# A change to a kernel

A Trainium2 kernel in raw Bass. Each change is traced through the code before it is run; then its result is given, and at the end why.

## The inputs

From the reference program:

~~~python
D_MODEL = 1024
BATCH = 1
SEQ = 256
DEPTH = 2
N_A = DEPTH // 2
N_B = DEPTH - N_A
HEAD_DIM = 64
MIX_WIDTH = D_MODEL
MEM_HEADS = 4
MEM_WIDTH = MEM_HEADS * HEAD_DIM
MEM_LEN = 256
CONV_CH = MIX_WIDTH - MEM_WIDTH
CONV_K = 3
NSA_HEADS = CONV_CH // HEAD_DIM
NSA_KV_GROUPS = 2
NSA_HPG = NSA_HEADS // NSA_KV_GROUPS
N_BRANCH = 3
NSA_Q_WIDTH = NSA_HEADS * HEAD_DIM
NSA_GATE_WIDTH = NSA_HEADS * N_BRANCH
CMP_LEN = 32
CMP_STRIDE = 16
CMP_HIDDEN = 256
SEL_BLOCK = 64
SEL_TOPK = 16
N_LOCAL_SEL = 2
WINDOW = 512
Q_BLOCK = 128
REL_BUCKETS = 32
REL_MAX_DIST = 1024
FF_DIM = 4 * D_MODEL
EPS = 1e-6
NEG = -1e30
FORCE_SCORE = 1e4
DEPTH_2 = 1
CHUNK = 64
NORM_EPS = 1e-6
RWKV_HEAD = 64
RWKV_WIDTH = D_MODEL
RWKV_HEADS = RWKV_WIDTH // RWKV_HEAD
DECAY_LORA = 64
AAA_LORA = 64
GATE_LORA = 128
RWKV_GN_EPS = 64e-5
RWKV_SPLITS = (RWKV_WIDTH, 2 * RWKV_WIDTH, 3 * RWKV_WIDTH, 3 * RWKV_WIDTH + DECAY_LORA, 3 * RWKV_WIDTH + DECAY_LORA + AAA_LORA)
SSD_WIDTH = 2 * D_MODEL
def setup_inputs(seed=0):
    out = dict(first_inputs(seed))
    for name, value in second_inputs(seed + 1).items():
        if name != "x":
            out[name + "_2"] = value
    return out
def setup_inputs(seed=0):
    import zlib
    import numpy as np
    out = dict(_drawn_inputs(seed))
    spreads = {}
    factors = {'b_q_gain': 5.214,
     'k_gain': 3.906,
     'mem_norm': 4.303,
     'mem_q_gain': 8.0,
     'mem_k_gain': 4.683,
     'b_gate_2': 3.558,
     'rwkv_w_decay_2': 4.713,
     'rwkv_k_k_2': 8.729,
     'rwkv_ln_g_2': 5.847,
     'rwkv_ln_b_2': 8.0,
     'ssd_norm_g_2': 3.428,
     'b_router_group_2': 38.469,
     'b_router_expert_2': 42.945,
     'cmp_pos': 2.811,
     'rwkv_r_k_2': 4.353,
     'ffn_norm_g_2': 4.361}
    for name, (base, spread) in spreads.items():
        noise = np.random.default_rng([zlib.crc32(name.encode()), seed]).standard_normal(out[name].shape)
        drawn = base * np.exp(spread * noise) if base else spread * noise
        out[name] = jnp.asarray(drawn.astype(out[name].dtype))
    for name, factor in factors.items():
        out[name] = (out[name] * factor).astype(out[name].dtype)
    return out
~~~

## The kernel

This version passes the check below. Parts that the changes do not touch are left out, as marked.

~~~python
from contextlib import ExitStack, contextmanager
import numpy as np
import concourse.bass as bass
from concourse import mybir
F32 = mybir.dt.float32
F32R = mybir.dt.float32r
BF16 = mybir.dt.bfloat16
I32 = mybir.dt.int32
ALU = mybir.AluOpType
ACT = mybir.ActivationFunctionType
AX = mybir.AxisListType
P = 128
S = 256
# ... lines 14 to 16 left out
HD = 64
# ... lines 18 to 29 left out
NC = S // CMP_S - 1
# ... lines 31 to 36 left out
CH = S // CT
R_COLS = 3 * RW + 2 * LORA + P
SW = 2048
SH = SW // HD
SG = 4
# ... lines 42 to 46 left out
RING = 4
SLOTS = 64
FAR = 1024.0
UC = 512
# ... lines 51 to 114 left out
        _, kc, cols = self.src[n]
# ... lines 116 to 121 left out
        before = [u for u in range(n - RING, -1, -RING) if self.src[u] is not None][:1]
        assert not before or before[0] < end
        if before and before[0] in self.done:
# ... lines 125 to 127 left out
    def prefetch(self, sp, end, ahead=0):
# ... lines 129 to 132 left out
def program(nc, a, out, at, dumps=()):
    with ExitStack() as ctx:
# ... lines 135 to 157 left out
        ps = ctx.enter_context(nc.psum_tensor("ps", [P, 8, 512], F32))
# ... lines 159 to 163 left out
        def c_(name):
            lo, hi = at[name]
            return const[:, lo:hi]
        ident = c_("ident")
# ... lines 168 to 173 left out
                    def _(sp):
                        sp.dma_start(dd, t[tuple(slice(None) for _ in t.shape)]).then_inc(ds, 16)
                        sp.wait_ge(ds, 16)
# ... lines 177 to 188 left out
        def mlp_units(layer):
            v = []
            for j in range(FF // UC):
                v.append(kxn(a["w_up"][layer], 0, D, j * UC, UC))
                v.append(kxn(a["w_down"][layer], j * UC, UC, 0, D))
# ... lines 194 to 221 left out
        for e in range(NE):
# ... lines 223 to 228 stand in the diff
            loaded = sem(name + "_loaded")
            n_banks = 8
            bank = lambda j: ps[:, j % n_banks]
            nth = [sum(on_vector(i) == on_vector(j) for i in range(j + 1)) for j in range(n_jobs)]
            with meeting() as block:
                @block.tensor
                def _(pe):
                    for j in range(n_jobs):
                        if j >= n_banks:
                            b = j - n_banks
                            pe.wait_ge(free_v if on_vector(b) else free_a, nth[b])
                        produce(pe, j, bank(j)).then_inc(full, 1)
                    for u, j in dict(uses).items():
                        stream.done[u] = (full, j + 1)
                @block.vector
                def _(dve):
                    chain = Chain(dve, chain_v)
                    for j in range(n_jobs):
                        if on_vector(j):
                            dve.wait_ge(full, j + 1)
                            consume(dve, j, bank(j), chain, True).then_inc(free_v, 1)
                @block.scalar
                def _(act):
                    chain = Chain(act, chain_a)
                    for j in range(n_jobs):
                        if not on_vector(j):
                            act.wait_ge(full, j + 1)
                            consume(act, j, bank(j), chain, False).then_inc(free_a, 1)
                @block.sync
                def _(sp):
                    for dst, src in loads:
                        sp.dma_start(dst, src).then_inc(loaded, 16)
                    if uses:
                        stream.prefetch(sp, max(dict(uses)) + 1, ahead)
# ... lines 263 to 269 stand in the diff
            followed, next_hi = sem(name + "_followed"), sem(name + "_next_hi")
            half_chunks = KD // 2
            n_banks = 8
            bank = lambda j: ps[:, j % n_banks]
            nth = lambda j: sum(on_vector(i) == on_vector(j) for i in range(j + 1))
            n_pieces = 2 * len(units)
            groups = sorted({first + h * half_chunks for _, first, _ in units for h in range(2)})
            whole = [], []
            n_full = n_used = 0
            for _, _, products in units:
# ... lines 280 to 283 left out
                n_full += len(done)
                n_used += not done
                whole[1].append((full, n_full) if done else (used, n_used))
            with ExitStack() as on:
# ... lines 288 to 292 left out
                def piece(n):
                    u = units[n // 2][0]
# ... lines 295 to 302 left out
                def programme(split_w, split_h, empty, later=None, split_next=None):
# ... lines 304 to 311 left out
                    for n in range(len(units)):
# ... lines 313 to 315 left out
                        if early and n == len(units) - 1:
# ... lines 317 to 325 left out
                with meeting() as block:
                    if on_pool:
                        @block.gpsimd
                        def _(pool):
# ... lines 330 to 335 stand in the diff
                                for step, (job, kind, c0, width, t, first, last) in \
                                        [(s, p) for s in steps(2 * n + half) for p in products]:
# ... lines 338 to 342 left out
                                    if half == 0 and first and job >= n_banks:
                                        b = job - n_banks
                                        pe.wait_ge(free_v if on_vector(b) else free_a, nth(b))
# ... lines 346 to 357 left out
                                    if last and half == 1:
# ... lines 359 to 364 stand in the diff
                        def split_w(n, s):
                            u = units[n // 2][0]
# ... lines 367 to 374 left out
                        def empty(j):
                            if not on_vector(j):
                                act.wait_ge(full, j + 1)
                                consume(act, j, bank(j), chain, False).then_inc(free_a, 1)
                            if act_then:
                                act.wait_ge(free_v, nth(j))
                                act_then(act, j).then_inc(followed, 1)
                        def split_next():
                            w, raw, u = early
# ... lines 384 to 388 left out
                    def _(dve):
# ... lines 390 to 400 left out
                        def empty(j):
                            if on_vector(j):
                                dve.wait_ge(full, j + 1)
                                consume(dve, j, bank(j), chain, True).then_inc(free_v, 1)
                        def later(j):
                            dve.wait_ge(followed, j + 1)
                            dve_then(dve, j, chain)
                        def split_next():
                            w, raw, u = early
# ... lines 410 to 412 left out
                        programme(split_w, split_h, empty, later if dve_then else None, split_next)
                    @block.sync
                    def _(sp):
                        for dst, source in loads:
                            sp.dma_start(dst, source).then_inc(loaded, 16)
                        for n, (u, _, _) in enumerate(units):
                            stream.done[u] = (w_lo, 2 * (n + 1) + 2)
                        stream.prefetch(sp, units[-1][0] + 1, ahead)
                        if loads:
                            sp.wait_ge(loaded, 16 * len(loads))
# ... lines 423 to 474 left out
        for name, _, n in gain_rows:
# ... lines 476 to 479 left out
        def gain(name, i=0, n=HD):
            lo = g_at[name][0] + i
            return gains[:, lo:lo + n]
# ... lines 483 to 491 left out
        def opening(mem, rows, table, hb, kn, kv, sq, st):
# ... lines 493 to 506 left out
            on_pool = [r for r in row_list if r[0]]
            x_banks = [4, 5, 6, 7, 0, 1, 2, 3]
            keys = lambda l: kv[:, l, :, 0:MW]
            with meeting() as block:
# ... lines 511 to 642 left out
                def _(pe):
# ... lines 644 to 665 left out
                    pe.wait_ge(rows_landed, 16 * len(on_pool))
# ... lines 667 to 669 left out
                    pe.matmul(ps[0:NH, 6, :], table[0:NBK + 1, :], c_("hot")[0:NBK + 1, :],
# ... lines 671 to 691 left out
        def norm(name, src, outs, scaled=None, sync=None):
            with ExitStack() as on:
# ... lines 694 to 701 left out
                with meeting() as block:
# ... lines 703 to 718 left out
                    def _(dve):
# ... lines 720 to 726 left out
                        for c in range(KD):
# ... lines 728 to 731 left out
                            for n, (gname, g0, (hi, lo)) in enumerate(in_parts):
                                dve.wait_ge(led, c * len(in_parts) + n + 1)
                                dve.scalar_tensor_tensor(lo[:, c, :], ps[:, c, 0:S], col(gname, g0 + c),
# ... lines 735 to 740 stand in the diff
                            pe.transpose(ps[:, c, 0:P], scaled[:, 0, c * P:(c + 1) * P], ident)
                        pe.wait_ge(scaled_a, 1)
                        for c in range(KD):
                            pe.transpose(ps[:, c, P:S], scaled[:, 1, c * P:(c + 1) * P], ident).then_inc(turned, 1)
                    @block.gpsimd
                    def _(pool):
                        pool.wait_ge(squares, NT)
                        pool.tensor_scalar(stat[:, 0, :], stat[:, 0, :], EPS, None, ALU.add).then_inc(squares, 1)
                        pool.wait_ge(squares, NT + 1)
                        pool.tensor_tensor(stat[:, 1, :], stat[:, 0, :], c_("minus_half")[:, 0:NT], ALU.pow)\
                            .then_inc(rooted, 1)
                    @block.sync
# ... lines 753 to 761 stand in the diff
                        act.activation(sq, src, ACT.Square, scale=HD ** -0.5 / k).then_inc(sums, 1)
                    for n, (dst, src, sq, st, g, k) in enumerate(items):
                        act.wait_ge(means, 2 * n + 2)
                        act.activation(st[:, 1], st[:, 0], ACT.Sqrt).then_inc(roots, 1)
                @block.vector
                def _(dve):
                    for n, (dst, src, sq, st, g, k) in enumerate(items):
# ... lines 769 to 772 left out
                    for dst, src in copies:
                        dve.tensor_copy(dst, src)
                    at = 0
                    for n, (dst, src, sq, st, g, k) in enumerate(items):
# ... lines 777 to 788 left out
        def attention(name, items, cat, cT=None):
            n = len(items)
# ... lines 791 to 794 left out
            for i, it in enumerate(items):
# ... lines 796 to 798 left out
            small = any(it["kind"] == "c" for it in items)
            deep = 3
            with ExitStack() as on:
# ... lines 802 to 815 left out
                def segments(buf, i):
                    it = items[i]
                    return buf[:, i % deep, 0:2 * it["per"]]
                def packed(i):
                    it = items[i]
                    return probs[:, i % deep, 0:2 * it["per"] * it["keys"]]
                with meeting() as block:
                    @block.tensor
                    def _(pe):
                        def scores(i):
                            it = items[i]
                            if i >= 2:
                                if items[i - 2]["kind"] == "mem":
# ... lines 829 to 834 left out
                        def turn(i):
                            it = items[i]
# ... lines 837 to 847 left out
                        def values(i):
                            it = items[i]
# ... lines 850 to 856 left out
                                p_t = cT[:, it["t"], b * P:(b + 1) * P] if where == "c" else pT[:, i % 2, b * P:(b + 1) * P]
                                mm = pe.matmul(dst, v, p_t, start=begin, stop=end)
# ... lines 859 to 867 stand in the diff
                                values(i - 1)
                    @block.vector
                    def _(dve):
                        chain = Chain(dve, chain_sem)
                        def maxima(i):
                            it = items[i]
# ... lines 874 to 904 left out
                        def scale(i):
                            it = items[i]
# ... lines 907 to 922 left out
                        def take(i):
                            it = items[i]
# ... lines 925 to 988 left out
        def add_projection(name, u0, src, early=None):
# ... lines 990 to 1010 left out
                def _(pe):
                    for c in range(chunks):
                        if c >= 8:
                            pe.wait_ge(left, c - 7)
                        for t in range(NT):
                            mm = pe.transpose(ps[:, c % 8, t * P:(t + 1) * P], src[:, t, c * P:(c + 1) * P], ident)
                        mm.then_inc(turned, 1)
                @block.scalar
                def _(act):
                    for c in range(chunks):
                        act.wait_ge(turned, c + 1)
                        act.activation(pair[0][:, c, :], ps[:, c % 8, 0:S], ACT.Copy, scale=scale(c) if scale else 1.0)\
                            .then_inc(led, 1)
                @block.vector
                def _(dve):
                    for c in range(chunks):
                        dve.wait_ge(led, c + 1)
                        dve.scalar_tensor_tensor(pair[1][:, c, :], ps[:, c % 8, 0:S], scale(c) if scale else 1.0,
                                                 pair[0][:, c, :].bitcast(F32), ALU.mult, ALU.subtract)\
                            .then_inc(left, 1)
        def close_sums(pe, closed=None):
            nought = c_("noughts").bitcast(BF16)
# ... lines 1033 to 1037 left out
        def mlp(layer, h_both, w_first):
# ... lines 1039 to 1047 left out
            ups, rest, rect, squared, hid_hi, hid_lo, downs, closed, w_hi, w_lo = \
                (sem(f"mlp{layer}_{s}") for s in ("ups", "rest", "summed", "squared", "hid_hi", "hid_lo", "downs",
# ... lines 1050 to 1052 left out
            with ExitStack() as on:
# ... lines 1054 to 1068 left out
                with meeting() as block:
                    @block.tensor
                    def _(pe):
                        nought = c_("noughts").bitcast(BF16)
# ... lines 1073 to 1107 left out
                    def _(act):
# ... lines 1109 to 1131 left out
                        act.activation(begun[:, 0:1], c_("noughts")[0:1, 0:1], ACT.Copy).then_inc(w_hi, 2)
# ... lines 1133 to 1140 left out
                    def _(dve):
# ... lines 1142 to 1161 left out
                        dve.tensor_copy(begun[:, 1:2], c_("noughts")[0:1, 0:1]).then_inc(w_lo, 2)
# ... lines 1163 to 1175 left out
                    def _(sp):
                        stream.prefetch(sp, u0)
                        with sp.Fori(0, trips - 1) as i:
                            for n in range(RING):
                                sp.wait_ge(w_lo, i * (body * pieces) + 2 * (n + 1))
                                sp.dma_start(stream.view(u0 + n), (up_v, down_v)[n % 2][i + 1, n // 2])\
                                    .then_inc(stream.sems[n], 16)
                        for n in range(RING):
                            stream.done[u0 + n_units - RING + n] = (w_lo, (trips - 1) * body * pieces + 2 * (n + 1))
                        stream.issued = u0 + n_units
                        stream.prefetch(sp, u0 + n_units)
        def conv_layer(kn, first):
            with ExitStack() as on:
# ... lines 1189 to 1203 left out
                units = [(u0 + n, 0, products[4 * n:4 * n + 4]) for n in range(5)]
# ... lines 1205 to 1213 left out
                def query_norm(dve, t, chain):
# ... lines 1215 to 1218 left out
                    g = gain("mem_q_gain").unsqueeze(1).broadcast_to(shape)
# ... lines 1220 to 1232 left out
                def query_roots(pool, taken, nth):
                    for t in range(NT):
                        pool.wait_ge(taken, nth(q_job + t))
                        pool.tensor_scalar(st[:, 0, t], st[:, 0, t], 1.0, EPS * HD, ALU.mult, ALU.add)\
                            .then_inc(q_added, 1)
                        pool.wait_ge(q_added, t + 1)
# ... lines 1239 to 1245 stand in the diff
                        src = (qn[:, t], kn[:, 1, t])[of]
# ... lines 1247 to 1252 left out
                early = mlp_first(0, first)
                add_projection("out0", unit["out0"], cat, early)
                return early[0]
        def memory_queries(layer, q, qT):
            with ExitStack() as on:
                qn = sb("mq_n", [P, NT, MW], on=on)
# ... lines 1259 to 1265 stand in the diff
            return dict(
                kind="mem", t=t, per=2, keys=M, factors=[], taker="scalar",
                scores=[(a_, k * M, M, qT[rows(a_), k, t * P:(t + 1) * P], mem_kT[rows(a_), layer, k, :])
                        for k in range(2) for a_ in range(2)],
                values=[(chunk0 + k, a_, mem_v[:, layer, kt, (2 * k + a_) * HD:(2 * k + a_ + 1) * HD],
# ... lines 1271 to 1278 left out
        def shared_kv(sh, hkv):
            with ExitStack() as on2:
# ... lines 1281 to 1303 left out
                    return copy(eng, vector, kv[:, t, second * 2 * P:(second + 1) * 2 * P], bank[:, 0:2 * P])
                stage("kv", 2 + 2 * NT, produce, consume, on_vector=lambda j: j < 2 or j % 2 == 0,
# ... lines 1306 to 1311 stand in the diff
                            for g in range(G):
                                for part in range(2):
                                    src = pair[:, i, g, part * CMP_S:part * CMP_S + NC * CMP_S]\
                                        .rearrange("p (c l two) -> p l c two", c=NC, two=2)[:, :, :, 0]
                                    pos = col("cmp_pos", i * CMP_L // 2 + part * half, half)
                                    dve.tensor_tensor(flat[:, i, part * half:(part + 1) * half, g * NC:(g + 1) * NC],
                                                      src, pos.unsqueeze(2).broadcast_to([P, half, NC]), ALU.add)
# ... lines 1319 to 1326 left out
                stage("cmp1", 2, mlp1, lambda eng, j, bank, chain, vector:
                      eng.activation(hidden[:, j, :], bank[0:G * NC, 0:CMP_H], ACT.Gelu_apprx_tanh),
                      on_vector=lambda j: False, uses={u1: 0, u1 + 1: 1})
# ... lines 1330 to 1355 left out
                stage("cmp2", 2, mlp2, take2, on_vector=lambda j: True)
                sq = sb("kn_sq", [P, 3, NT, G, HD], on=on2)
                st = sb("kn_st", [P, 3, 2, NT, G], on=on2)
                items = [([cdup[:, :, w].unsqueeze(1) for w in range(2)], kc[:, :, :, :], sq[0:NC, 2, 0:1],
                          st[0:NC, 2, :, 0:1], gain("k_gain", 0)[0:NC, :], 1.0)]
                for b in range(2):
                    src = heads(kv[:, :, 2 * b * P:(2 * b + 1) * P])
                    items.append(([dup[:, b, :, :, w] for w in range(2)], src, sq[:, b], st[:, b],
                                  gain("k_gain", (1 + b) * HD), 1.0))
                head_norm("kn", items, copies=[(sh["v"][b][:, :, :], kv[:, :, (2 * n + 1) * P:(2 * n + 2) * P])
# ... lines 1366 to 1384 left out
        def nsa_layer(sh, first):
            with ExitStack() as on:
# ... lines 1387 to 1426 left out
                items = []
# ... lines 1428 to 1466 left out
                early = mlp_first(1, first)
                add_projection("out1", unit["out1"], cat, early)
                return early[0]
        def rwkv(by_a):
            with ExitStack() as on:
# ... lines 1472 to 1477 left out
                with ExitStack() as on2:
# ... lines 1479 to 1488 left out
                    split_stage("rwkv_in", feature_products(u0, n_ch), consume, hT, on_vector=lambda j: True,
# ... lines 1490 to 1508 left out
                with meeting() as block:
                    @block.tensor
                    def _(pe):
                        for n in range(CH):
                            for c in range(RC):
                                for hp in range(2):
                                    mm = pe.matmul(ps[rows(hp), n, c * CT:(c + 1) * CT], y_of[rows(hp), n, c, :],
                                                   c_("ident64")[rows(hp), :], start=True, stop=True)
                            mm.then_inc(turned, 1)
                    @block.scalar
                    def _(act):
                        for n in range(CH):
                            act.wait_ge(turned, n + 1)
                            act.activation(pair[0][:, :, n * CT:(n + 1) * CT],
                                           ps[:, n].rearrange("p (c s) -> p c s", c=RC), ACT.Copy).then_inc(led, 1)
                    @block.vector
                    def _(dve):
                        for n in range(CH):
                            dve.wait_ge(led, n + 1)
                            part = slice(n * CT, (n + 1) * CT)
                            dve.tensor_tensor(pair[1][:, :, part], ps[:, n].rearrange("p (c s) -> p c s", c=RC),
                                              pair[0][:, :, part].bitcast(F32), ALU.subtract)
                project("up_rwkv", unit["up_rwkv"], None, by_a, pair=pair)
        def rwkv_prepare(on, lora, r, k, v, w_da, w_g, qr, bh, kh, kk, carry, bonus, gate):
# ... lines 1533 to 1548 left out
            ident64 = c_("ident64")
# ... lines 1550 to 1552 left out
            units = lambda z, h: z[:, h * half * CH:(h + 1) * half * CH, :]
            wide = lambda v, n: v.unsqueeze(2).broadcast_to([P, n, S])
            chunks = lambda z, h: part(z, h).rearrange("p c (n s) -> p (c n) s", n=CH)
# ... lines 1556 to 1569 stand in the diff
                            mm = pe.matmul(ps[:, 4, t * RH + 2 * c:t * RH + 2 * c + 2], tmp[:, c, t * P:(t + 1) * P],
                                           c_("headsel"), start=True, stop=True)
                    mm.then_inc(lengths, 1)
                    pe.wait_ge(up_out, 2 * RC)
                    for n in range(CH):
                        for c in range(RC):
                            for hp in range(2):
# ... lines 1577 to 1582 stand in the diff
                            for t in range(NT):
                                lo = (c % 2) * S + t * P
# ... lines 1585 to 1602 left out
                def _(act):
# ... lines 1604 to 1618 left out
                    for h in range(2):
                        s_ = units(sums, h)
                        q_, r_ = units(qr, h)[:, :, 0:CT], units(qr, h)[:, :, CT:]
# ... lines 1622 to 1637 left out
                def _(dve):
# ... lines 1639 to 1642 left out
                    for c in range(RC):
                        dve.wait_ge(up_out, 2 * c + 1)
                        last = dve.tensor_tensor_scan(sums[:, c * CH:(c + 1) * CH, :].rearrange("p n s -> p (n s)"),
                                                      c_("restart"), dec[:, c, :], 0.0, ALU.mult, ALU.add)
# ... lines 1647 to 1681 left out
                def _(pool):
                    chain = Chain(pool, chain_p)
                    chain(pool.tensor_scalar(keep[:, :], col("k_a", 0, RC), -1.0, 1.0, ALU.mult, ALU.add))
                    for c in range(RC):
                        pool.wait_ge(up_out, 2 * c + 2)
                        last = pool.tensor_scalar(kh[:, c, :], aa[:, c, :], col("k_a", c), keep[:, c:c + 1],
                                                  ALU.mult, ALU.add)
                    last.then_inc(khat, 1)
        def rwkv_chunks(on, v, r, k, gate, bonus, qr, bh, kh, kk, carry):
# ... lines 1691 to 1792 left out
                def _(pe):
                    for n, (g, p, s) in enumerate(order):
                        if s >= 0:
                            pe.wait_ge(taken, n - 1)
                            products(pe, g, p, s).then_inc(made, 1)
# ... lines 1798 to 1856 left out
            with meeting() as block:
                @block.tensor
                def _(pe):
                    for n in range(CH):
                        for s in range(3):
                            for p in range(2):
                                if s == 2:
                                    pe.wait_ge(seq_taken, at_step[(n, 1, p)])
                                if (n, s, p) in at_step:
                                    if before(n, s, p):
                                        pe.wait_ge(seq_taken, before(n, s, p))
                                    sequence(pe, n, s, p).then_inc(seq_made, 1)
                        for p in range(2):
# ... lines 1870 to 1875 stand in the diff
                    wide = lambda z: z.unsqueeze(2).broadcast_to([P, RC, HD])
                    def step(n, s, p):
# ... lines 1878 to 1933 left out
        def ssd(keep):
            HG = SH // SG
            GW = SW // SG
            with ExitStack() as on:
# ... lines 1938 to 1941 left out
                with ExitStack() as on2:
                    dts = sb("ssd_dt", [SH, 6, S], on=on2)
                    xT = sb("ssd_xT", [P, SW // P, S], on=on2)
                    nx, nb = SW // P, 2 * SG
                    n_raw = 3
                    raws = sb("ssd_raw", [P, n_raw, S], on=on2)
                    part = lambda j: xT[:, j, :] if j < nx else bc[:, j - nx, :]
                    chunk_bank = lambda j: ps[:, (j // 2) % 6, (j % 2) * S:(j % 2 + 1) * S]
                    full, raw_out, tapped, tap_chain, opened, x_turned, xs_out = \
                        (sem("xbc_" + s) for s in ("full", "raw_out", "tapped", "tap_chain", "opened", "x_turned", "xs_out"))
# ... lines 1952 to 1962 left out
                    with meeting() as block:
                        @block.tensor
                        def _(pe):
# ... lines 1966 to 1980 left out
                            def turn_x(i4):
                                pe.wait_ge(opened, 4 * i4 + 4)
                                for t in range(NT):
                                    if i4:
                                        pe.wait_ge(xs_out, 2 * i4 + t - 1)
# ... lines 1986 to 1991 left out
                            for n in range(6):
                                unit_products(n)
                                if 1 <= n <= nx // 4:
                                    turn_x(n - 1)
                            pe.wait_ge(dt_made, 1)
                            pe.wait_ge(xs_out, nx // 2 - 1)
                            for i, src in enumerate((z_, u_)):
                                for t in range(NT):
# ... lines 2000 to 2005 stand in the diff
                                if n < 2:
# ... lines 2007 to 2016 left out
                            def first_tap(j):
# ... lines 2018 to 2020 left out
                                act.activation(part(j), chunk_bank(j), ACT.Identity, bias=col("ssd_conv_b", j),
                                               scale=col("ssd_conv_w", 3 * (nx + nb) + j))
# ... lines 2023 to 2027 left out
                            def take_x(i4):
                                for t in range(NT):
                                    act.wait_ge(x_turned, 2 * i4 + t + 1)
                                    act.activation(xs[:, t, i4 * 512:(i4 + 1) * 512], ps[:, 6 + t], ACT.Copy)\
                                        .then_inc(xs_out, 1)
# ... lines 2033 to 2039 left out
                            for n in range(6):
# ... lines 2041 to 2047 left out
                                if 2 <= n <= nx // 4 + 1:
# ... lines 2049 to 2113 left out
                        def _(sp):
                            stream.done[ud] = (dt_full, 1)
                            for n in range(6):
                                stream.done[u0 + n] = (w_lo, 2 * (n + 1) + 1)
                            stream.prefetch(sp, u0 + 3)
                            sp.wait_ge(dt_made, 1)
                            sp.dma_start(acs_row, u_).then_inc(row_out, 16)
                            stream.prefetch(sp, u0 + 6)
                            sp.wait_ge(row_out, 16)
# ... lines 2123 to 2145 left out
                incl = c_("strict_incl")[:, P:]
                per_head = lambda z: z.rearrange("p (h d) -> p h d", d=HD)
                wide = lambda z: z.unsqueeze(2).broadcast_to([P, HG, HD])
                with meeting() as block:
                    @block.sync
                    def _(sp):
                        for q in range(2 * SG):
                            if q >= 2:
                                sp.wait_ge(segs, (q - 1) * HH)
                            sp.dma_start(acs[:, q % 2, :, :], bass.AP(acs_row.tensor, q * HH * S, [[0, P], [1, HH * S]])
                                         .rearrange("p (h s) -> p h s", h=HH)).then_inc((rows_in, rows_in2)[q % 2], 16)
                        for g in range(SG):
                            stream.done[uz + g] = (z_made, NT * (g + 1))
                        stream.prefetch(sp, uz + SG)
                    @block.tensor
                    def _(pe):
# ... lines 2162 to 2172 left out
                        for g in range(SG):
# ... lines 2174 to 2179 stand in the diff
                            if g >= 2:
# ... lines 2181 to 2248 left out
                    def _(pool):
                        for g in range(SG):
                            pool.wait_ge(means, g + 1)
                            pool.tensor_tensor(st[:, 1, g], st[:, 0, g], c_("minus_half")[:, 0:NT], ALU.pow)\
                                .then_inc(roots, 1)
                    @block.vector
                    def _(dve):
# ... lines 2256 to 2272 left out
                        def weigh(h):
# ... lines 2274 to 2315 left out
                        for h in range(SH):
# ... lines 2317 to 2321 left out
                            weigh(h)
# ... lines 2323 to 2341 left out
        def project(name, u0, src, dst, parts=1, pair=None, depth=3, loads=()):
            units = [(u0 + half * parts + r, r * KD, [(half * NT + t, "token", 0, UC, t, r == 0, r == parts - 1)
                                                      for t in range(NT)])
                     for half in range(2) for r in range(parts)]
            split_stage(name, units, lambda eng, j, bank, chain, vector:
                        copy(eng, vector, dst[:, j % NT, (j // NT) * UC:(j // NT + 1) * UC], bank),
                        src, pair=pair, depth=depth, loads=loads)
        def merge(by_a, by_b, bias, gates):
            with ExitStack() as on:
# ... lines 2351 to 2353 left out
                def weigh(dve, j, chain):
# ... lines 2355 to 2359 left out
                        dve.tensor_tensor(part(by_a), part(by_a), src, ALU.add)
                split_stage("gate", token_products(ug, 4), lambda eng, j, bank, chain, vector:
# ... lines 2362 to 2368 stand in the diff
                add_projection("out2", unit["out2"], mT)
        NR = NG + NE
# ... lines 2371 to 2380 left out
        def router(flag, scaled, h_tok, rank, wr, gate_parts, eye, rows, stored):
            with ExitStack() as on:
# ... lines 2383 to 2405 left out
                before = c_("strict_incl")[:, 0:P]
                with meeting() as block:
                    @block.tensor
                    def _(pe):
# ... lines 2410 to 2412 left out
                        nought = c_("noughts").bitcast(BF16)
                        for b in range(4, 8):
                            pe.matmul(ps[:, b], nought[:, 0:P], nought[:, 0:UC], start=True, stop=False)
                        pe.wait_ge(feature_out, 1)
# ... lines 2417 to 2422 stand in the diff
                        pe.matmul(ps[:, 2, NE:2 * NE], before, flat(mask, 1), start=False, stop=True)\
# ... lines 2424 to 2429 left out
                        pe.matmul(ps[0:1, 0, S:S + 1], c_("ones")[:, 0:1], late_any[:, :], start=True,
# ... lines 2431 to 2445 left out
                    def _(dve):
# ... lines 2447 to 2464 left out
                        first_max(gsel[:, :, :], gl, s1[:, 0, :], c_("desc4"), shape4, None, s1[:, 1, :])
# ... lines 2466 to 2479 left out
                        first_max(one[:, 0], pr[:, :, :], s1[:, 0, :], c_("desc8"), shape8, None, s1[:, 1, :])
                        chain(dve.tensor_scalar(t8[:, :, :], one[:, 0], -2.0, None, ALU.mult))
                        chain(dve.tensor_tensor(left[:, :, :], pr[:, :, :], t8[:, :, :], ALU.add))
                        first_max(one[:, 1], left[:, :, :], s1[:, 2, :], c_("desc8"), shape8, None, s1[:, 1, :])
# ... lines 2484 to 2528 left out
                    def _(sp):
                        sp.wait_ge(taken, 1)
                        sp.dma_start(gate_row, rows[:, :]).then_inc(stored, 16)
# ... lines 2532 to 2540 left out
        def experts_stage(h_tok, rank_col, more, landed_more, gate_parts, eye, rows_stored, final_row, final_landed):
# ... lines 2542 to 2547 left out
            with ExitStack() as on:
# ... lines 2549 to 2579 left out
                with meeting() as block:
# ... lines 2581 to 2641 left out
                    def _(act):
# ... lines 2643 to 2650 left out
                        act.activation(y_hi[:, :], c_("noughts"), ACT.Copy).then_inc(y_out, 1)
# ... lines 2652 to 2657 left out
                    def _(dve):
# ... lines 2659 to 2692 left out
                        dve.tensor_copy(y_lo[:, :], c_("noughts")).then_inc(y_rest, 1)
                        dve.tensor_copy(spread[:, 1, :], c_("noughts")[:, 0:S]).then_inc(spread_ready, 1)
# ... lines 2695 to 2707 left out
                    def _(sp):
                        stream.prefetch(sp, u0)
                        sp.dma_start(final_row[:, :], everywhere(a["final_norm_g_2"], D)).then_inc(final_landed, 16)
                        sp.wait_ge(rows_stored, 16)
                        for n in range(n_slots, 3 * NE):
                            e, kind = divmod(n - n_slots, 3)
                            sp.wait_ge(lowered if kind == 2 else grown, e + 1)
                            sp.dma_start(slot(n), stream.src[u0 + n][0]).then_inc(landed(n), 16)
# ... lines 2716 to 2771 left out
                    def _(act):
                        with act.If(any_late(act)):
                            with act.Fori(0, trips) as i:
                                for b in range(body):
                                    for m in range(nb):
                                        act.wait_ge(grown, i * (body * 2 * nb) + (b * 2 * nb + m + 1))
                                        act.activation(both(act_, m), ps[:, m], ACT.Silu).then_inc(opened, 1)
# ... lines 2779 to 2824 left out
        def final_norm(row, landed):
            with ExitStack() as on:
# ... lines 2827 to 2831 left out
                with meeting() as block:
                    @block.sync
                    def _(sp):
                        for t in range(NT):
                            sp.wait_ge(done, t + 1)
                            sp.dma_start(out[0, t * P:(t + 1) * P, :], y[:, t, :]).then_inc(stored, 16)
                        sp.wait_ge(stored, 16 * NT)
                    @block.scalar
                    def _(act):
                        act.activation(sq[:, 0, :], x[:, 0, :], ACT.Square, scale=D ** -0.5, accum_out=st[:, 0, 0:1])\
                            .then_inc(sums, 1)
                    @block.vector
                    def _(dve):
                        dve.scalar_tensor_tensor(sq[:, 1, :], x[:, 1, :], 1.0 / D, x[:, 1, :], ALU.mult, ALU.mult,
                                                 accum_out=st[:, 0, 1:2]).then_inc(sums, 1)
                        dve.wait_ge(rooted, 1)
                        dve.wait_ge(landed, 16)
                        for t in range(NT):
                            dve.scalar_tensor_tensor(y[:, t, :], x[:, t, :], st[:, 1, t:t + 1], row[:, :],
                                                     ALU.mult, ALU.mult).then_inc(done, 1)
                    @block.gpsimd
                    def _(pool):
                        pool.wait_ge(sums, NT)
                        pool.tensor_scalar(st[:, 0, :], st[:, 0, :], EPS, None, ALU.add).then_inc(sums, 1)
                        pool.wait_ge(sums, NT + 1)
                        pool.tensor_tensor(st[:, 1, :], st[:, 0, :], c_("minus_half")[:, 0:NT], ALU.pow).then_inc(rooted, 1)
# ... lines 2858 to 2862 left out
        ahead = ctx.enter_context(ExitStack())
# ... lines 2864 to 2944 left out
~~~

## The check

Each version is built for the chip and then run in the instruction-level simulator with its race detector on. The run must end, and the outputs must be finite and agree with the reference within bounds. A version can fail by a data race, a semaphore race, a deadlock, NaN or inf, wrong values, a read of memory that it has not written, or a refusal by the build. The simulator fills memory that was never written with NaN and refuses most reads of bytes that still belong to an earlier tile.

## Change 1, to the kernel above

~~~diff
--- before.py
+++ after.py
@@ -223,6 +223,10 @@
             experts += [(a["w_exp_gate_2"][e], KD, DE), (a["w_exp_up_2"][e], KD, DE), (a["w_exp_down_2"][e], DE // P, D)]
         plan("moe", *experts)
         stream.count()
+        def keep_warm(pe, n, bank=7):
+            nought = c_("noughts").bitcast(BF16)
+            for _ in range(n):
+                pe.matmul(ps[:, bank], nought[:, 0:P], nought[:, 0:UC], start=True, stop=True)
         def stage(name, n_jobs, produce, consume, on_vector=lambda j: j % 2 == 0, uses=(), loads=(), ahead=0):
             full, free_v, free_a = sem(name + "_full"), sem(name + "_free_v"), sem(name + "_free_a")
             chain_v, chain_a = sem(name + "_chain_v"), sem(name + "_chain_a")
@@ -263,7 +267,7 @@
                     if loads:
                         sp.wait_ge(loaded, 16 * len(loads))
         def split_stage(name, units, consume, src, pair=None, depth=3, on_vector=lambda j: j % 2 == 0, loads=(),
-                        act_then=None, dve_then=None, on_pool=None, early=None, ahead=0):
+                        act_then=None, dve_then=None, on_pool=None, early=None, ahead=0, warm_after=0):
             full, used, free_v, free_a = (sem(f"{name}_{s}") for s in ("full", "used", "free_v", "free_a"))
             w_hi, w_lo, h_hi, h_lo = (sem(f"{name}_{s}") for s in ("w_hi", "w_lo", "h_hi", "h_lo"))
             chain_v, chain_a, loaded = sem(name + "_chain_v"), sem(name + "_chain_a"), sem(name + "_loaded")
@@ -330,6 +334,7 @@
                             on_pool(pool, free_v, nth)
                     @block.tensor
                     def _(pe):
+                        keep_warm(pe, 8)
                         for n, (u, first_chunk, products) in enumerate(units):
                             for half in range(2):
                                 _, w = piece(2 * n + half)
@@ -359,6 +364,10 @@
                                         mm.then_inc(full, 1)
                                 if half == 0 or not products[-1][6]:
                                     mm.then_inc(used, 1)
+                        if warm_after:
+                            quiet = units[0][2][0][0]
+                            pe.wait_ge(free_v if on_vector(quiet) else free_a, nth(quiet))
+                            keep_warm(pe, warm_after, quiet % n_banks)
                     @block.scalar
                     def _(act):
                         chain = Chain(act, chain_a)
@@ -735,6 +744,7 @@
                                                          hi[:, c, :].bitcast(F32), ALU.mult, ALU.subtract)
                     @block.tensor
                     def _(pe):
+                        keep_warm(pe, 11)
                         for c in range(KD):
                             if c % 4 == 0:
                                 pe.wait_ge(scaled_v, c // 4 + 1)
@@ -753,9 +763,12 @@
                     def _(sp):
                         if sync:
                             sync(sp)
-        def head_norm(name, items, copies=()):
+        def head_norm(name, items, copies=(), warm=26):
             sums, means, roots, scale = (sem(f"{name}_{s}") for s in ("squares", "means", "roots", "scale"))
             with meeting() as block:
+                @block.tensor
+                def _(pe):
+                    keep_warm(pe, warm)
                 @block.scalar
                 def _(act):
                     for dst, src, sq, st, g, k in items:
@@ -859,9 +872,12 @@
                             mm.then_inc(given, 1)
                         for i in range(min(2, n)):
                             scores(i)
+                        keep_warm(pe, 8)
                         for i in range(n + 1):
                             if i + 2 < n:
                                 scores(i + 2)
+                            if 0 < i < 3 and n > 2:
+                                keep_warm(pe, 4)
                             if i < n:
                                 turn(i)
                             if i:
@@ -1239,7 +1255,7 @@
                         pool.tensor_tensor(st[:, 1, t], st[:, 0, t], c_("minus_half")[:, 0:MH], ALU.pow)\
                             .then_inc(q_roots, 1)
                 split_stage("a_in", units, consume, hT, on_vector=lambda j: j >= nconv, on_pool=query_roots,
-                            ahead=RING - 1)
+                            ahead=RING - 1, warm_after=20)
                 def turn(pe, j, bank):
                     of, pair = divmod(j, MW // P)
                     for t in range(NT):
@@ -1259,7 +1275,7 @@
                 sq = sb("mq_sq", [P, NT, MW], on=on)
                 st = sb("mq_st", [P, 2, NT, MH], on=on)
                 head_norm(f"mq{layer}", [([heads(qn)], heads(q), heads(sq), st,
-                                          gain("mem_q_gain", layer * HD), HD ** -0.5)])
+                                          gain("mem_q_gain", layer * HD), HD ** -0.5)], warm=12)
                 turn_into(f"mq_turn{layer}", qn, MW // P, qT)
         def memory_item(layer, t, qT, chunk0, empty):
             rows = lambda parity: slice(parity * HD, (parity + 1) * HD)
@@ -1306,6 +1322,9 @@
                       uses={u0: 1 + NT, u0 + 1: 1 + 2 * NT})
                 half = CMP_S // 2
                 with meeting() as block:
+                    @block.tensor
+                    def _(pe):
+                        keep_warm(pe, 10)
                     @block.vector
                     def _(dve):
                         for i in range(2):
@@ -1556,14 +1575,18 @@
             with meeting() as block:
                 @block.tensor
                 def _(pe):
+                    keep_warm(pe, 9)
                     pe.wait_ge(opened, 1)
                     for j in range(2 * RC):
                         c, which = divmod(j, 2)
+                        if j == 4:
+                            keep_warm(pe, 14)
                         lo = which * LORA
                         if j >= 4:
                             pe.wait_ge(up_out, j - 3)
                         pe.matmul(ps[:, j % 4, 0:S], w_da[lo:lo + LORA, c * P:(c + 1) * P], lora[lo:lo + LORA, 0, :],
                                   start=True, stop=True).then_inc(up, 1)
+                    keep_warm(pe, 8)
                     pe.wait_ge(squared, 2)
                     for t in range(NT):
                         for c in range(RC):
@@ -1577,6 +1600,7 @@
                                 mm = pe.matmul(ps[head(hp), n, tok(c)], v[head(hp), c, tok(n)], ident64[head(hp), :],
                                                start=True, stop=True)
                         mm.then_inc(v_turned, 1)
+                    keep_warm(pe, 6)
                     pe.wait_ge(inverted, 1)
                     for b in range(4):
                         for c in (2 * b, 2 * b + 1):
@@ -1870,6 +1894,7 @@
                             if n:
                                 pe.wait_ge(y_out, 2 * (n - 1) + p + 1)
                             outputs(pe, n, p).then_inc(y_made, 1)
+                    keep_warm(pe, 28, 0)
                 @block.vector
                 def _(dve):
                     chain = Chain(dve, work)
@@ -2000,6 +2025,7 @@
                                     lo = (i * NT + t) * SH
                                     mm = pe.transpose(ps[:, 6, lo:lo + SH], src[:, t * P:(t + 1) * P], ident[0:SH, 0:SH])
                             mm.then_inc(dt_turned, 1)
+                            keep_warm(pe, 24)
                         @block.scalar
                         def _(act):
                             def split_w(n, s):
@@ -2174,6 +2200,7 @@
                             pe.matmul(ps[:, g, 0:S], bc[:, g, 0:P], bc[:, SG + g, :], start=True, stop=True)
                             pe.matmul(ps[:, g, S:3 * P], bc[:, g, P:], bc[:, SG + g, P:], start=True, stop=True)\
                                 .then_inc(cb_made, 1)
+                        keep_warm(pe, 14)
                         pe.wait_ge(cb_taken, SG)
                         for g in range(SG):
                             w = stream.arrived(pe, uz + g)
@@ -2362,7 +2389,7 @@
                             eng.tensor_tensor(gate_of(j), bank, bias[:, cols_of(j)], ALU.add),
                             hT, on_vector=lambda j: True,
                             act_then=lambda act, j: act.activation(gate_of(j), gate_of(j), ACT.Sigmoid),
-                            dve_then=weigh)
+                            dve_then=weigh, warm_after=26)
             with ExitStack() as on:
                 mT = sb("mergedT", [P, KD, S], on=on)
                 turn_into("merge_turn", by_a, KD, mT)
@@ -2417,6 +2444,7 @@
                         for t in range(NT):
                             mm = pe.transpose(ps[:, 1, t * NR:(t + 1) * NR], lgT[:, t * P:(t + 1) * P], ident[0:NR, 0:NR])
                         mm.then_inc(logits_in, 1)
+                        keep_warm(pe, 28)
                         pe.wait_ge(masked, NT)
                         pe.matmul(ps[:, 2, 0:NE], before, flat(mask, 0), start=True, stop=True)
                         pe.matmul(ps[:, 2, NE:2 * NE], c_("ones"), flat(mask, 0), start=True, stop=False)
~~~

### Trace

1. The hunks in order.
- New `keep_warm(pe, n, bank=7)`: n matmuls of [128,128] by [128,512] zeros over all of one PSUM bank, `start=True`, no semaphore.
- `split_stage`: 8 at the head on bank 7. With `warm_after`, a tail on bank `quiet % n_banks` after a wait on `free_v` or `free_a`.
- `norm`: 11, bank 7.
- `head_norm`: a new tensor block, 26 (12 for the memory queries).
- `attention`: 8 after the first scores and 4 in trips 1 and 2, bank 7.
- `a_in`: `warm_after=20`.
- `shared_kv`: a new tensor block, 10.
- `rwkv_prepare`: 9, 14, 8 and 6 on bank 7.
- `rwkv_chunks`: 28 on bank 0 at the end.
- `ssd`: 24 on bank 7 after `dt_turned`, then 14 in the next block.
- Gate stage: `warm_after=26`.
- `router`: 28 on bank 7 after `logits_in`.

2. Operands. `nought[:, 0:P]` and `nought[:, 0:UC]` are bf16 views of the constant `noughts`, the same view that `router` already gives to a matmul into `ps[:, b]`. The output is 512 fp32 columns, exactly one 2 KiB bank. Legal. `const` is read only, so SBUF has no new writer. Everything turns on who still holds the PSUM bank.

3. Heads of blocks. In `split_stage` the 8 fillers precede every product of that block on PE. Job 7 writes bank 7 later, and the Trainium skill's TensorE page says matmuls start and complete in program order. Its first matmul overwrites. In `norm`, `pe.transpose(ps[:, c, 0:P], ...)` with c = 7 likewise comes after the fillers on PE. No reader inside those blocks can come before a semaphore raised later. Whether the end of `meeting()` joins the engines is not printed, but the existing stages start on bank 0 with no wait of their own.

4. `head_norm` and the pooling block of `shared_kv`: the printed lines of the other engines read SBUF tiles (`src`, `sq`, `st`, `pair`, `pos`). No printed PSUM operand appears, so bank 7 has no visible rival.

5. The tail for the gate stage. `token_products(ug, 4)` has 4 units and NT = 2 token tiles, so 8 jobs if each unit gives one per tile. `quiet = units[0][2][0][0]` is then 0, with bank 0. `on_vector` is true, so PE waits for `free_v >= 1`. Job 0 is the only user of bank 0, and `eng.tensor_tensor(gate_of(j), bank, ...)` raises `free_v` on completion. `act_then` touches only SBUF. This use is ordered.

6. The tail for `a_in`. Units are `(u0 + n, 0, products[4 * n:4 * n + 4]) for n in range(5)`, so 20 products. The widths: 5 × 512 = 2560 output columns. As feature tiles of 128 by 256 tokens plus the query tiles, that is 20 × 256 = 5120 fp32 PSUM columns. Eight banks hold 4096. So banks must be reused, whatever the left-out numbering is. With one job per product, job 0 uses bank 0, then jobs 8 and 16 use it too.

7. Question: does the wait cover the last user of that bank? Before job 8, PE waits for `nth(0)`; before job 16, it waits for `nth(8)`. Unit 0 holds jobs 0..3, unit 2 holds 8..11, unit 4 holds 16..19. After unit 4, half 1, PE executes `pe.wait_ge(free_a, nth(0))`. `on_vector=lambda j: j >= nconv` puts job 0 on ACT, so the value is 1. That count was passed long ago; it had to be there before job 8 began. The wait is empty.

8. What follows: PE raises `full` for job 16 on its last step in unit 4. ACT then does `act.wait_ge(full, 17)` and `consume(act, 16, bank(16), ...)`, a read of bank 0. PE goes straight on to 20 matmuls over all of bank 0. Nothing orders ACT's read before those writes; only `free_a` at job 16's count would. The memory page calls a TensorE write beside a ScalarE read in one bank and quadrant a collision, and the read may also get zeros. The printed code supports a race here. The exact job numbers are in left-out lines, but step 6 forces reuse.

9. `ssd`, the filler after `dt_turned`. `take_x` reads `ps[:, 6 + t]` and raises `xs_out` once for each t. With nx = 16, i4 runs 0..3, so 8 increments in all; the last, for i4 = 3 and t = 1, belongs to the read of bank 7. Before the dt transposes PE waits for `xs_out >= nx // 2 - 1`, that is 7. That covers bank 6 for i4 = 3, which is enough for the transposes into `ps[:, 6, ...]`. It does not cover bank 7. `dt_made` is waited on by SP between the prefetch to `u0 + 3` and that to `u0 + 6`, so it looks to be raised part-way through the stage, though its producer is left out. The new 24 matmuls hit bank 7 while ACT may still read the eighth block. A second unordered pair, again TensorE write against ScalarE read.

10. `attention`: bank 7 usage by `scores`, `turn` and `values` is in left-out lines; not decidable. `rwkv_prepare`: `j % 4` uses banks 0..3, lengths bank 4, `v_turned` banks 0..3 with CH = 4. Bank 7 is not visibly held before the inverted phase. `rwkv_chunks`, bank 0: use by the last `sequence` or `outputs` is not printed. In the next `ssd` block, `cb_made` uses banks 0..3, so bank 7 is clear in the printed part.

11. `router`: banks 4..7 are opened with `start=True, stop=False` before `feature_out`. The filler comes after `logits_in`, on bank 7. Whether the sums in bank 7 have been taken by then rests on left-out lines.

12. Weighing. No deadlock arises: each new wait is for a count already guaranteed, and the fillers wait on nothing. The build sees legal operands. Program order meets `a_in` first: its tail overwrites the bank that a later job reuses while ACT reads it, guarded only by job 0's count. The `ssd` filler adds a second race on bank 7. Zeros read there would also give wrong values, but the detector should report the unordered accesses first. The forecast is a data race.

Verdict before the run: it fails with a data race (chance of passing: 5 in 100).

### Result

The version failed with a data race.

~~~text
PsumBankConflict: PSUM bank conflict (core 0): PE WRITE(ps) and the earlier DVE READ(ps) both use PSUM bank 0, partitions 0-31, and nothing orders them: the earlier instruction is DVE instruction #73 and engine PE is only synchronized with DVE instructions through #52.
Prior Instruction I-1053 : DVE TensorCopy wait:S[a_in_full_28_2]>=17 out=[dt.float32@conv_q_set:[[512, 128], [1, 256]]] in=[dt.float32@ps_set:[[4096, 128], [1, 256]]]  update:S[a_in_chain_v_28_10]++1
Current Instruction I-897 :  PE Matmult wait:S[a_in_free_a_28_5]>=1 out=[dt.float32@ps_set:[[4096, 128], [1, 512]]] in=[dt.bfloat16@const_set+4064:[[5088, 128], [1, 512]], dt.bfloat16@const_set+4064:[[5088, 128], [1, 128]]] start_tensor_calc=True stop_tensor_calc=True tile_size=(128, 128) tile_position=(0, 0) 
~~~

## Trying a fix

Steps 7 and 8 found it; the reader is DVE, not ACT. I-897's `a_in_free_a` >= 1 covers job 0, while I-1053, waiting for `a_in_full` >= 17, reads job 16 in bank 0. The tail needs its bank's last job. Step 9's `ssd` slip gets its eighth count.

~~~diff
--- before.py
+++ after.py
@@ -366,5 +366,5 @@
                                     mm.then_inc(used, 1)
                         if warm_after:
-                            quiet = units[0][2][0][0]
+                            quiet = max(0, max(p[0] for _, _, products in units for p in products) - n_banks + 1)
                             pe.wait_ge(free_v if on_vector(quiet) else free_a, nth(quiet))
                             keep_warm(pe, warm_after, quiet % n_banks)
@@ -2026,4 +2026,5 @@
                                     mm = pe.transpose(ps[:, 6, lo:lo + SH], src[:, t * P:(t + 1) * P], ident[0:SH, 0:SH])
                             mm.then_inc(dt_turned, 1)
+                            pe.wait_ge(xs_out, nx // 2)
                             keep_warm(pe, 24)
                         @block.scalar
~~~

With jobs 0 to 19, `quiet` becomes 12: bank 4, whose next user would be job 20. The gate stage keeps job 0. In `ssd`, count 8 includes the read of bank 7, and `take_x` needs nothing from the fillers, so no deadlock is visible. The main risk is a second conflict in `attention`, `router` or `rwkv_chunks`, whose bank readers are partly left out; a pass is still likelier. Chance of passing: 77 in 100.

The patched version stopped with an error in the simulator.

~~~text
RuntimeError: I-11706: start=True matmul into ps clears the has_written bits of its PSUM bank on partitions 0-127 while an accumulation group is still open there (no stop=True yet): that group's next start=False matmul would overwrite its partial sums instead of accumulating
~~~

### A second try, on top of the first

The first conflict no longer shows in this run; a later fault does. I-11706 is a `start=True` matmul into `ps` on partitions 0-127, where a group is still open. The message names neither bank nor stage, so the site is inferred. `router` is the likely one: its loop over banks 4 to 7 issues `start=True, stop=False`, and after `logits_in` the added `keep_warm(pe, 28)` issues `start=True, stop=True` into bank 7. The lines that would close that group are left out. A filler there must neither clear nor end the group. With `start=False, stop=False` its zero operands add nothing to the columns the opening matmul already wrote in full. Moving to bank 2 or 3 would rest on uses not printed. The other fillers meet no printed open group.

~~~diff
--- before.py
+++ after.py
@@ -224,8 +224,8 @@
         plan("moe", *experts)
         stream.count()
-        def keep_warm(pe, n, bank=7):
+        def keep_warm(pe, n, bank=7, alone=True):
             nought = c_("noughts").bitcast(BF16)
             for _ in range(n):
-                pe.matmul(ps[:, bank], nought[:, 0:P], nought[:, 0:UC], start=True, stop=True)
+                pe.matmul(ps[:, bank], nought[:, 0:P], nought[:, 0:UC], start=alone, stop=alone)
         def stage(name, n_jobs, produce, consume, on_vector=lambda j: j % 2 == 0, uses=(), loads=(), ahead=0):
             full, free_v, free_a = sem(name + "_full"), sem(name + "_free_v"), sem(name + "_free_a")
@@ -2446,5 +2446,5 @@
                             mm = pe.transpose(ps[:, 1, t * NR:(t + 1) * NR], lgT[:, t * P:(t + 1) * P], ident[0:NR, 0:NR])
                         mm.then_inc(logits_in, 1)
-                        keep_warm(pe, 28)
+                        keep_warm(pe, 28, alone=False)
                         pe.wait_ge(masked, NT)
                         pe.matmul(ps[:, 2, 0:NE], before, flat(mask, 0), start=True, stop=True)
~~~

If `router` is the site, the 28 fillers add zeros to a group that stays open, so the bits and the sums survive and the later closing matmul finds what it expects. No wait or space is added. The risks are that the open group belongs to another stage, that a left-out read of bank 7 runs beside the fillers, or that another fault follows. A pass is more likely than not. Chance of passing: 72 in 100.

The patched version passed the check.

The runs confirm both repairs that a message asked for: only the `router` filler's flags differ between the last two, so the inferred site held, though its closing lines stayed a guess. The added `ssd` wait was not tested alone. The first try calls the `ssd` filler a slip, but whether that read was unordered also depends on the left-out producer of `dt_made`. Nothing was run on a chip. This is a cure that keeps all fillers; it gives up the overlap of the `a_in` tail with the job that it now waits for, and of the `ssd` fillers with the eighth copy. That this job is 12 rests on a numbering in left-out lines; the formula picks a bank's last job for any job numbers that run without a gap.

## Why change 1 failed

The deciding rule is that a filler must be ordered after the last earlier read of its bank; here the release by the bank's last job gives that order. It follows from `bank = lambda j: ps[:, j % n_banks]` and the message's bank rule. Before the change, the wait under `if j >= n_banks` in `stage`, and its twin on `job` in `split_stage`, guarded each reuse, and no printed line in those blocks wrote a bank after its last job.

The second fault has another rule. The PSUM page says that a group's first matmul clears the bits of its whole bank in the quadrants written and overwrites. A filler with `start=True` in an open group therefore replaces any partial sums by zeros, however well it is ordered. The simulator stops at the open group itself. Before the change, no printed line in `router` restarted bank 7 after opening it.

A chip is exposed too. The PSUM page says a TensorE write and a VectorE read in one bank and quadrant at once raise `PSUM_COLLISION` with wrong read data, and a late read would find zeros. How often the two overlap there is not run.

The trace in hindsight. The forecast was right; steps 7 and 8 decided it.

Step 8 is false in "ACT then does `act.wait_ge(full, 17)`" and "only `free_a` at job 16's count": the reader is DVE, so job 16 releases through `free_v`. Step 12 repeats it in "while ACT reads it".

Step 6's 5120 columns and step 7's jobs per unit rested on left-out lines; the message settles only that job 16 exists. Steps 5 and 10 also leaned on lines not printed.

Step 9's counts for `ssd` hold: 8 increments of `xs_out`, wait for 7, the eighth being bank 7. No run reported this pair, and the producer of `dt_made`, for which PE also waits, is left out. So "A second unordered pair" in step 9 and "adds a second race" in step 12 are not shown. The patched version orders the pair in any case with `pe.wait_ge(xs_out, nx // 2)`, which is 8.

Step 11 quoted the opening `start=True, stop=False` but asked only whether the sums had been taken. The question was whether the group was still open; the second run stopped there, and step 12 did not count it.

To carry over. When filler matmuls are added to a PSUM bank that a stage reuses round-robin, check that they are ordered after the last earlier read of that bank, for example by the release of that job on the engine that drains it. A count already needed for an earlier reuse does not give that order. Check also that no accumulation group is open in the bank and quadrants that a `start=True` filler writes.
